# A change to a kernel

A Trainium2 kernel in raw Bass. Each change is traced through the code before it is run; then its result is given, and at the end why.

## The inputs

From the reference program:

~~~python
D_MODEL = 1024
BATCH = 1
SEQ = 256
DEPTH = 1
PLE_DIM = 256
D_POOL = 512
POOL_WINDOWS = (2, 4, 8, 16)
N_POOL_GROUPS = len(POOL_WINDOWS)
POOL_GROUP = D_POOL // N_POOL_GROUPS
D_ATTN = D_MODEL - D_POOL
N_HEADS = 8
HEAD_DIM = D_ATTN // N_HEADS
MOBA_BLOCK = 256
MOBA_TOPK = 3
Q_CHUNK = 32
NUM_BUCKETS = 32
MAX_DISTANCE = 128
D_FF = 2816
CONV_WIDTH = 3
EPS = 1e-6
D_IN = D_POOL + 3 * D_ATTN
DEPTH_2 = 2
CONV_WIDTH_2 = 512
CONV_K = 3
SWA_HEADS = 8
SWA_KV_HEADS = 2
SWA_HEAD_DIM = 64
WINDOW = 128
SWA_BLOCK = 128
GLA_HEADS = 4
GLA_DK = 64
GLA_DV = 128
GLA_GATE_RANK = 16
GLA_GATE_TAU = 16.0
GLA_CHUNK = 64
MLA_HEADS = 4
MLA_Q_RANK = 256
MLA_KV_RANK = 128
MLA_NOPE = 64
MLA_ROPE = 32
MLA_V = 128
MLA_BLOCK = 128
ROPE_THETA = 10000.0
D_FF_2 = ((-(-8 * D_MODEL // 3) + 255) // 256) * 256
ALPHA = (2.0 * DEPTH_2) ** 0.25
BETA = (8.0 * DEPTH_2) ** -0.25
LN_EPS = 1e-5
RMS_EPS = 1e-6
N_EVEN = (DEPTH_2 + 1) // 2
N_ODD = DEPTH_2 // 2
EVEN_IN = sum(EVEN_SPLITS)
def setup_inputs(seed=0):
    out = dict(first_inputs(seed))
    for name, value in second_inputs(seed + 1).items():
        if name != "x":
            out[name + "_2"] = value
    return out
def setup_inputs(seed=0):
    import zlib
    import numpy as np
    out = dict(_drawn_inputs(seed))
    spreads = {}
    factors = {'conv_b': 3.52,
     'ev_sinks_2': 8.0,
     'od_gla_w_gate_2': 3.902,
     'od_gla_b_gate_2': 8.0,
     'od_gla_norm_g_2': 8.0,
     'od_mla_q_norm_g_2': 8.0,
     'od_mla_kv_norm_g_2': 8.0}
    for name, (base, spread) in spreads.items():
        noise = np.random.default_rng([zlib.crc32(name.encode()), seed]).standard_normal(out[name].shape)
        drawn = base * np.exp(spread * noise) if base else spread * noise
        out[name] = __import__('jax').numpy.asarray(drawn.astype(out[name].dtype))
    for name, factor in factors.items():
        out[name] = (out[name] * factor).astype(out[name].dtype)
    return out
~~~

## The kernel

This version passes the check below. Parts that the changes do not touch are left out, as marked.

~~~python
from contextlib import ExitStack
import math
import numpy as np
import concourse.bass as bass
from concourse import mybir
F32 = mybir.dt.float32
F32R = mybir.dt.float32r
U8 = mybir.dt.uint8
ALU = mybir.AluOpType
ACT = mybir.ActivationFunctionType
AX_X = mybir.AxisListType.X
P = 128
SEQ = 256
D = 1024
NCH = D // P
# ... lines 16 to 23 left out
MLA_H, MLA_QK = 4, 96
NEG = -1e30
UNIT = 1024
SLOTS = 6
# ... lines 28 to 47 left out
LEVELS = (0, 1, 2, 4, 8, 16, 32, 64)
class Cursor:
    def __init__(self):
        self.n, self.turn, self.per = 0, None, 0
    def at(self, more=0):
# ... lines 53 to 55 left out
        self.turn, self.per, self.start = turn, per, self.n
# ... lines 57 to 59 left out
class Chain:
    def __init__(self, eng, sem):
        self.eng, self.sem, self.count = eng, sem, Cursor()
    def done(self, ins):
        self.count.n += 1
        return ins.then_inc(self.sem, 1)
    def settle(self):
        self.eng.wait_ge(self.sem, self.count.at())
def build(nc, d, out):
    with ExitStack() as ctx:
# ... lines 70 to 82 left out
        sq = sb("sq", [P, NCH, SEQ])
        proj = sb("proj", [P, 16, SEQ])
# ... lines 85 to 90 left out
        bias = sb("bias", [P, HEADS, 384])
        logit = sb("logit", [P, 2, 384])
        probT = sb("probT", [P, 2, 384])
        stat = sb("stat", [P, 2, 8])
        work = sb("work", [P, 17, SEQ])
        vec = sb("vec", [P, N_VEC])
        ident = sb("ident", [P, P])
        flip = sb("flip", [P, P])
        mean_w = sb("mean_w", [P, 3, P])
        wpool = sb("wpool", [P, 4, P])
        w_gate = sb("w_gate", [16, 256])
        rel = sb("rel", [BUCKETS + 1, HEADS])
        invc = sb("invc", [P, 4, 16])
        masks = sb("masks", [P, 2, 384])
        rope = sb("rope", [P, SEQ])
        gmask = sb("gmask", [P, len(LEVELS), P], U8)
        scan0 = sb("scan0", [P, SEQ])
        pt = sb("pt", [P, 2, SEQ])
        ps = ctx.enter_context(nc.psum_tensor("ps", [P, 8, 512], F32))
        scratch = nc.dram_tensor("bias_rows", (HEADS, 384), F32, kind="Internal")
        gmask_f = proj[:, 12:16, :].rearrange("p a b -> p (a b)").rearrange("p (l k) -> p l k", l=len(LEVELS))
        skew = y
        strip = work[0:BUCKETS + 1, 15:17, 0:192]
        table = work[0:HEADS, 13:15, 0:192]
        pads = work[:, 0:13, :].rearrange("p a b -> p (a b)")[:, 0:12 * (16 + SEQ)] \
            .rearrange("p (k c t) -> p k c t", k=3, c=4)
        u_pad, pad_b, pad_c = pads[:, 0], pads[:, 1], pads[:, 2]
        h_hi, h_lo = mix_hi[:, 0:2, :], mix_lo[:, 0:2, :]
        p_hi, p_lo = mix_hi[:, 2:4, :], mix_lo[:, 2:4, :]
        h_fp, gate, conv, gate_n = (proj[:, i:i + 2, :] for i in (0, 2, 4, 6))
        flat = work[:, :, :].rearrange("p a b -> p (a b)")
        att = flat[:, 0:1024].rearrange("p (a b) -> p a b", a=2)
# ... lines 123 to 129 stand in the diff
        mk = wide[:, 1024:2048].rearrange("p (h t) -> p h t", h=4)
        mv = wide[:, 2048:3072].rearrange("p (t n) -> p t n", t=2)
        swa_k = y[:, 0, :]
        gla_o = proj[:, 12:16, :].rearrange("p (a c) t -> p a (c t)", a=2)
        names = """vec_loaded consts_loaded late_loaded pool_const table_ready table_copied table_stored skew_loaded
            flip_done bias_copied split_hi_done split_done units_done sq_ready sq_summed mean_done stat_done var_ready tok_rinv_ready spread_done
            x_ready norm_hi operand_ready acc_free z_ready centred evac
            pooled pool_mixed mix_ready scores_done logits_done shift_ready probs_done probs_scaled
            probT_done probT_copied heads_done conv_done gate_act h_ready scaled
            p_hi_done p_split sig_done gate_z gate_zb softplus_done decay_ready decay_exp decayed
            level_done level_kept cross_kept gla_out gla_sq gla_copied
            mla_sq mla_normed rinv_ready mla_hi mla_split rope_done mla_evac
            act_step dve_step result_ready acc_done pool_step gate_summed rinv_copied out_stored""".split()
        S = {n: sem(n) for n in names}
        raw_loaded = [sem(f"raw_loaded_{s}") for s in range(SLOTS)]
        EV_IN, EV_EVEN, EV_ODD = 0, 14, 14 + 19
        x_loaded = [sem(f"x_loaded_{i}") for i in range(4)]
        POOL_CONSTS = 8
        level_bank = (0, 2, 6, 0, 2, 6, 6, 0)
        STATISTICS = (2, 2, 2, 2, 2, 2, 4, 8, 2, 2)
        def bank(b, a=0, n=512):
            return ps[:, b, a:a + n]
        def chunk(b, c):
            return ps[:, b, c * SEQ:c * SEQ + SEQ]
        def acc(c):
            return chunk(c // 2, c % 2)
        def pair(t, i):
            return t[:, 2 * i:2 * i + 2, :]
        def bank2(b):
            return ps[:, b, :].rearrange("p (c t) -> p c t", c=2)
        def vcol(name, c, n=1):
            at = VEC[name] + c
            return vec[:, at:at + n]
        def fp(ap):
            return ap.bitcast(F32)
        def over(ap, n):
            return ap.unsqueeze(1).to_broadcast([ap.shape[0], n, ap.shape[1]])
        def halves(t, m):
            v = t.rearrange("p (g r) -> p g r", r=2 * m)
            return v[:, :, 0:m], v[:, :, m:2 * m]
# ... lines 170 to 174 left out
        def _(sp):
# ... lines 176 to 183 left out
            with sp.Fori(1, rounds) as r:
                at = [sp.snap(r * SLOTS + s) for s in range(SLOTS)]
                for s in range(SLOTS):
                    sp.wait_ge(S["split_done"], r * SLOTS + (s - SLOTS + 1))
                    sp.dma_start(raw[:, s, :], d["stream"][bass.ds(at[s], 1)].rearrange("a p n -> p (a n)")
# ... lines 189 to 196 left out
        consts = [("rel", rel[:]), ("strip", strip), ("ident", ident[:]), ("flip", flip[:]), ("invc", invc[:])]
        late_consts = [("wpool", wpool[:]), ("masks", masks[:]), ("p", pt[:]), ("rope", rope[:]), ("gmask", gmask_f),
                       ("scan0", scan0[:]), ("w_gate", w_gate[:])]
        @block.gpsimd
        def _(pool):
            def inverse_root(i):
                n = STATISTICS[i]
                pool.wait_ge(S["var_ready"], i + 1)
                m = pool.tensor_tensor(tok_rinv[:, 0:n], tok_var[:, 0:n], minus_half[:, 0:n], ALU.pow)
                if i == 2:
                    m.then_inc(S["pool_step"], 1)
                    pool.wait_ge(S["pool_step"], 1)
                    m = pool.tensor_copy(tok_ffn[:], tok_rinv[:, 0:2])
                if i == 3:
                    m.then_inc(S["pool_step"], 1)
                    pool.wait_ge(S["pool_step"], 2)
                    m = pool.tensor_tensor(tok_rinv[:, 0:2], tok_rinv[:, 0:2], tok_ffn[:], ALU.mult)
                m.then_inc(S["tok_rinv_ready"], 1)
            pool.memset(mean_w[:, 0, :], 1.0 / D).then_inc(S["pool_const"], 1)
            pool.memset(mean_w[:, 1, :], 1.0 / 256).then_inc(S["pool_const"], 1)
            pool.memset(mean_w[:, 2, :], 1.0 / 128).then_inc(S["pool_const"], 1)
            pool.memset(minus_half[:], -0.5).then_inc(S["pool_const"], 1)
            pool.memset(pad_b[:, :, 0:16], 0.0).then_inc(S["pool_const"], 1)
            pool.memset(pad_c[:, :, 0:16], 0.0).then_inc(S["pool_const"], 1)
            pool.memset(u_pad[:, :, 0:16], 0.0).then_inc(S["pool_const"], 1)
            inverse_root(0)
            pool.wait_ge(S["table_copied"], 1)
            pool.dma_start(scratch.ap().rearrange("h (a b) -> h a b", a=2), table).then_inc(S["table_stored"], 16)
            pool.wait_ge(S["table_stored"], 16)
            pool.dma_start(skew[:], bass.AP(scratch, 0, [[1, P], [384, HEADS], [1, SEQ]])
                           ).then_inc(S["skew_loaded"], 16)
            pool.wait_ge(S["late_loaded"], 16 * len(late_consts))
# ... lines 229 to 234 stand in the diff
                if i > 2:
                    pool.wait_ge(S["decay_exp"], i - 2)
                m, g = LEVELS[min(i, 7)], gdd[:, i % 2, :]
                bl, br = halves(gb, m)
                dl, dr = halves(g, m)
                ref = bl[:, :, m - 1:m].to_broadcast(list(bl.shape))
                b, dd = quarters(gb), quarters(g)
                if i < 7:
                    pool.tensor_tensor(dl, ref, bl, ALU.subtract).then_inc(S["pool_step"], 1)
                    pool.tensor_tensor(dr, br, ref, ALU.subtract).then_inc(S["decay_ready"], 1)
                elif i == 7:
                    pool.tensor_tensor(dl, ref, bl, ALU.subtract).then_inc(S["pool_step"], 1)
                    pool.tensor_copy(dr, br).then_inc(S["decay_ready"], 1)
# ... lines 248 to 254 stand in the diff
                                       ).then_inc(S["pool_step"], 1)
                    pool.tensor_copy(dd[2], b[2]).then_inc(S["pool_step"], 1)
                    pool.tensor_tensor(dd[3], b[3], b[2][:, :, 63:64].to_broadcast(list(b[0].shape)), ALU.add
                                       ).then_inc(S["decay_ready"], 1)
                if i == inverse_root_at:
                    inverse_root(6)
            for i in range(7, len(STATISTICS)):
                inverse_root(i)
        @block.tensor
        def _(pe):
            unit, sq_count, hidden, head_count = Cursor(), Cursor(), Cursor(), Cursor()
            def take():
                pe.wait_ge(S["split_done"], unit.at(1))
                return unit.n % SLOTS
            def given(last):
                last.then_inc(S["units_done"], 1)
                unit.n += 1
            def three(o, wh, wl, xh, xl, start, stop, **kw):
                pe.matmul(o, wh, xh, start=start, stop=False, **kw)
                pe.matmul(o, wh, xl, start=False, stop=False, **kw)
                return pe.matmul(o, wl, xh, start=False, stop=stop, **kw)
            def first_chunks(o, p, operand):
                slots = (unit.n % SLOTS, (unit.n + 1) % SLOTS)
                for part in (((0,), (1,)) if operand == 0 else ((0, 1),)):
                    pe.wait_ge(S["split_done"], unit.at(part[-1] + 1))
                    for k in range(NCH):
                        if k % 2 == 0:
                            pe.wait_ge(S["norm_hi"], 4 * operand + k // 2 + 1)
                        w = slice(k * P, k * P + P)
                        for i in part:
                            s, dst = slots[i], (o, p)[i]
                            pe.matmul(dst, w_hi[:, s, w], op_hi[:, k, :], start=k == 0, stop=False)
                            pe.matmul(dst, w_lo[:, s, w], op_hi[:, k, :], start=False, stop=False)
                for k in range(NCH):
                    if k % 2 == 0:
                        pe.wait_ge(S["operand_ready"], 4 * operand + k // 2 + 1)
                    w = slice(k * P, k * P + P)
                    m = [pe.matmul(dst, w_hi[:, s, w], op_lo[:, k, :], start=False, stop=k == NCH - 1)
                         for dst, s in zip((o, p), slots)]
                for last in m:
                    given(last)
            def out_chunk(o):
                s = take()
                for k in range(NCH):
                    w = slice(k * P, k * P + P)
                    m = three(o, w_hi[:, s, w], w_lo[:, s, w], op_hi[:, k, :], op_lo[:, k, :], k == 0, k == NCH - 1)
                given(m)
            def in_chunk(xh, xl, first, last, by_bank=True, half=None):
                s = take()
                for c in range(NCH) if half is None else range(4 * half, 4 * half + 4):
                    w = slice(c * P, c * P + P)
# ... lines 306 to 311 left out
            def token_unit(n, xh, xl, k0, kn, last, s=None, col=0, banks=(4, 5)):
                s = take()
                for k in range(kn):
                    w = slice(k * n, k * n + n)
                    for t in range(2):
                        tok = slice(t * P, t * P + P)
                        o = bank(banks[t], 0, n)
# ... lines 319 to 323 left out
            def mean_over_features(b, src):
                for piece in range(1, 4):
                    z_seen[0] += 1
                    pe.wait_ge(S["z_ready"], z_seen[0])
                    for c in (2 * piece, 2 * piece + 1):
                        z = sq[:, c - 2, :] if piece == 1 else src[:, c, :]
# ... lines 330 to 340 left out
            def square_mean(b):
                def src(c):
# ... lines 343 to 345 left out
                    return sq[:, c, :]
                token_means(b, [(0, 0, [lambda c=c: src(c) for c in (0, 1, 4)])])
            sums = [0]
            def spread(places):
                spreads[0] += 1
                pe.wait_ge(S["tok_rinv_ready"], spreads[0])
                for i, (col, b, at) in enumerate(places):
                    m = pe.matmul(bank(b, at, P), tok_rinv[:, col:col + 1].to_broadcast([P, P]), ident[:],
# ... lines 354 to 392 left out
            def attention(n, q, k, v, o, fillers, mixed, between={}):
                h0 = head_count.n
                fillers = [[c if isinstance(c, tuple) else (c, None) for c in f] for f in fillers]
                order = [c for f in fillers for c, _ in f]
# ... lines 397 to 399 left out
                def scores(h):
# ... lines 401 to 403 left out
                    pe.matmul(bank(b, 0, P), q(h)[:, 0:P], k(h)[:, 0:P], start=True, stop=True)
                    pe.matmul(bank(b, P, SEQ), q(h)[:, P:SEQ], k(h), start=True, stop=True
                              ).then_inc(S["scores_done"], 1)
                def turn(h):
# ... lines 408 to 411 left out
                    for j in range(3):
                        m = pe.transpose(bank(6, j * P, P), logit[:, g % 2, j * P:j * P + P], ident[:])
# ... lines 414 to 439 left out
            def bias_tile(h):
# ... lines 441 to 444 left out
                pe.matmul(bank(h % 4, 0, P), flip[:], skew[:, h, P:SEQ], start=True, stop=True)
                pe.matmul(bank(h % 4, P, SEQ), flip[:], skew[:, h, :], start=True, stop=True
# ... lines 447 to 469 left out
            for g in range(4):
                m = pe.matmul(chunk(6 + g // 2, g % 2), wpool[:, g, :], proj[:, g, :], start=True, stop=True)
            m.then_inc(S["pool_mixed"], 1)
            pe.wait_ge(S["evac"], EV_IN + 14)
            attention(
                HEADS,
                q=lambda h: proj[h % 2 * 64:h % 2 * 64 + 64, 4 + h // 2, :],
                k=lambda h: proj[h % 2 * 64:h % 2 * 64 + 64, 8 + h // 2, :],
# ... lines 478 to 487 left out
            for c in range(NCH):
                if c >= 4:
                    pe.wait_ge(S["sig_done"], c - 3)
                if c == 0:
                    first_chunks(chunk(5, 0), chunk(6, 0), 2)
                elif c > 1:
                    out_chunk(chunk(4 + (c + 1) % 4, 0))
            for c in range(17):
                if c >= 4:
                    pe.wait_ge(S["evac"], EV_EVEN + c - 3)
                if c == 0:
                    first_chunks(chunk(0, 0), chunk(1, 0), 3)
                elif c > 1:
                    out_chunk(chunk(c % 4, 0))
            token_unit(128, op_hi, op_lo, 0, 8, True)
            pe.wait_ge(S["evac"], EV_EVEN + 19)
            attention(
                HEADS,
                q=lambda h: proj[h % 2 * 64:h % 2 * 64 + 64, 12 + h // 2, :],
                k=lambda h: swa_k[h % 2 * 64:h % 2 * 64 + 64, :],
                v=lambda h, t: vtok[:, t, h % 2 * 64:h % 2 * 64 + 64],
                o=lambda h: (h % 2 * 64, 12 + h // 2 if h % 2 == 0 else None),
                fillers=[[0], [1], [2], [(3, 0)], [(3, 1)], [(4, 0)], [(4, 1)], [(5, 0)], [(5, 1), (6, 0)], [(6, 1), 7]], mixed=lambda c: c + 9)
            mean_over_features(4, y)
            mean_square(7)
            feed_forward(4)
            mean_over_features(4, y)
            mean_square(7)
            def level(i):
                b = level_bank[i]
                if i:
                    pe.wait_ge(S["decayed"], i)
                before = [j for j in range(i) if level_bank[j] == b]
# ... lines 521 to 535 stand in the diff
                    pe.wait_ge(S["evac"], EV_ODD + c - 3)
                if c == 0:
                    first_chunks(chunk(0, 0), chunk(1, 0), 5)
                elif c > 1:
                    out_chunk(chunk(c % 4, 0))
                if c == 5:
                    pe.wait_ge(S["evac"], EV_ODD + 5)
                    for a in range(2):
                        m = pe.matmul(chunk(7, a), w_gate[:, a * P:a * P + P], proj[0:16, 2, :], start=True, stop=True)
                    m.then_inc(S["gate_z"], 1)
            pe.wait_ge(S["mla_sq"], 1)
            token_means(6, [(0, 1, [sq[:, 4, :], sq[:, 5, :]]), (2, 2, [sq[:, 6, :]])])
            pe.wait_ge(S["evac"], EV_ODD + 12)
            for i in range(4):
                token_unit(512, op_hi, op_lo, 2 * i, 2, i == 3)
                if i == 2:
                    pe.wait_ge(S["rinv_ready"], 1)
                    pe.wait_ge(S["gate_zb"], 1)
                level(i)
                if i == 0:
                    spread([(j, 6, j * P) for j in range(4)])
            level(4)
            level(5)
            s = take()
            pe.wait_ge(S["mla_split"], 1)
            pe.wait_ge(S["level_kept"], 4)
            for h in range(MLA_H):
                for k in range(2):
                    w = slice(k * 512 + h * P, k * 512 + h * P + P)
                    m = three(chunk(h // 2, h % 2), w_hi[:, s, w], w_lo[:, s, w], mix_hi[:, 4 + k, :],
                              mix_lo[:, 4 + k, :], k == 0, k == 1)
            given(m)
            level(6)
            s = take()
            pe.wait_ge(S["level_kept"], 5)
            pe.wait_ge(S["evac"], EV_ODD + 14)
            for h in range(MLA_H):
                w = slice(h * P, h * P + P)
                three(chunk(2 + h // 2, h % 2), w_hi[:, s, w], w_lo[:, s, w], mix_hi[:, 6, :], mix_lo[:, 6, :], True, True)
            for t in range(2):
                a, b = mix_hi[:, 6, t * P:t * P + P], mix_lo[:, 6, t * P:t * P + P]
                pe.matmul(bank(4 + t), a, w_hi[:, s, 512:1024], start=True, stop=False)
                pe.matmul(bank(4 + t), a, w_lo[:, s, 512:1024], start=False, stop=False)
                m = pe.matmul(bank(4 + t), b, w_hi[:, s, 512:1024], start=False, stop=True)
            given(m)
            pe.wait_ge(S["mla_evac"], 1)
            pe.wait_ge(S["rope_done"], 1)
            level(7)
            pe.wait_ge(S["mla_evac"], 3)
            def across():
# ... lines 586 to 595 stand in the diff
                for h in range(GLA_H):
                    a, r = h // 2, h % 2
                    v0, v1 = vtok[:, 0, h * P:h * P + P], vtok[:, 1, h * P:h * P + P]
                    pe.matmul(bank(2 + a, r * SEQ, P), v0, att[:, r, 2 * a * P:2 * a * P + P], start=True, stop=True)
                    pe.matmul(bank(2 + a, r * SEQ + P, P), v1, att[:, r, (2 * a + 1) * P:(2 * a + 2) * P],
                              start=True, stop=False)
                    m = pe.matmul(bank(2 + a, r * SEQ + P, P), v0, cross[:, r, a * P:a * P + P], start=False, stop=True)
                m.then_inc(S["gla_out"], 1)
            def gla_statistic():
                pe.wait_ge(S["gla_sq"], 2)
                token_means(4, [(2 * h, 2, [sq[:, h, :]]) for h in range(GLA_H)])
            attention(
                MLA_H,
                q=lambda h: mq[0:MLA_QK, h, :], k=lambda h: mk[0:MLA_QK, h, :],
                v=lambda h, t: mv[:, t, h * P:h * P + P],
                o=lambda h: (0, 16 + h if h else None),
                fillers=[[], [], [], [4], [5], [6, 7, 0, 1, 2, 3]],
                mixed=lambda c: 17 + c - 4 if c >= 4 else 22 if c < 2 else 24,
                between={0: across, 2: gla_values, 3: lambda: pe.wait_ge(S["gla_copied"], 1), 4: gla_statistic,
                         5: lambda: spread([(2 * h + t, 4 + h // 2, h % 2 * SEQ + t * P)
                                            for h in range(GLA_H) for t in range(2)])})
            mean_over_features(4, y)
            mean_square(7)
            feed_forward(6)
            mean_over_features(4, y)
            mean_square(7)
            assert unit.n == UNITS
        @block.scalar
        def _(act):
            own = Chain(act, S["act_step"])
            unit, split, head_count, hidden = (Cursor() for _ in range(4))
            def split_hi():
                s, turn = split.n % SLOTS, split.n // SLOTS
                act.wait_ge(raw_loaded[s], 16 * turn + 16 if split.turn is None else split.turn * 16 + (16 * turn + 16))
                if split.turn is not None or split.n >= SLOTS:
                    act.wait_ge(S["units_done"], split.at(1 - SLOTS))
# ... lines 632 to 637 left out
            def unit_done():
                act.wait_ge(S["units_done"], unit.at())
# ... lines 640 to 646 left out
            def squares(i, src):
                act.activation(pair(sq, i), src, ACT.Square).then_inc(S["sq_ready"], 1)
# ... lines 649 to 661 left out
            def operand_hi_plus(shift, layer):
                for i in range(4):
                    act.wait_ge(S["scaled"], seen["scaled"] + i + 1)
                    for c in (2 * i, 2 * i + 1):
                        m = act.activation(op_hi[:, c, :], sq[:, c, :], ACT.Identity, bias=vcol(shift, layer * 8 + c))
                    m.then_inc(S["norm_hi"], 1)
                seen["scaled"] += 4
            def copy_out(dst, src, func=ACT.Copy, scale=1.0):
                act.activation(dst, src, func, scale=scale).then_inc(S["evac"], 1)
# ... lines 671 to 679 left out
            def attention(n, fillers, sink=None, between={}):
                h0 = head_count.n
                for t in range(n + 2):
                    if t >= 2:
# ... lines 684 to 687 left out
                        act.activation(probT[:, g % 2, :], bank(6, 0, 384), ACT.Copy).then_inc(S["probT_copied"], 1)
                    for _ in range(fillers[t]):
# ... lines 690 to 745 left out
            for _ in range(3):
# ... lines 747 to 754 left out
            for i in range(4):
                step()
                for h in (2 * i, 2 * i + 1):
                    act.wait_ge(S["flip_done"], h + 1)
                    act.activation(bias[:, h, :], bank(h % 4, 0, 384), ACT.Copy).then_inc(S["bias_copied"], 1)
            unit_done()
            for t in range(2):
                copy_out(vtok[:, t, :], bank(4 + t), scale=tok_rinv[:, t:t + 1])
# ... lines 763 to 776 left out
            for c in range(NCH):
                step()
                unit_done()
                act.activation(sq[:, c, :], chunk(4 + (c + 1) % 4, 0), ACT.Sigmoid).then_inc(S["sig_done"], 1)
            operand_hi(x, "x_ready")
            for c in range(17):
                step()
                unit_done()
                copy_out(proj[:, c, :] if c < 16 else swa_k, chunk(c % 4, 0))
            step()
            unit_done()
            for t in range(2):
                copy_out(vtok[:, t, 0:P], bank(4 + t, 0, P))
# ... lines 790 to 795 left out
            def decay(i):
                act.wait_ge(S["decay_ready"], i)
                if i > 2:
                    act.wait_ge(S["decayed"], i - 2)
                act.activation(gee[:, i % 2, :], gdd[:, i % 2, :], ACT.Exp, scale=1.0 / GLA_TAU
                               ).then_inc(S["decay_exp"], 1)
            places = (8, 9, 10, 11, 2, 0, 1, 3, 4, 5, 6, 7)
            for c in range(12):
                step()
                unit_done()
                copy_out(proj[:, places[c], :], chunk(c % 4, 0), ACT.Silu if c < 4 else ACT.Copy,
                         0.125 if c in (8, 9) else 1.0)
                if c == 6:
                    act.wait_ge(S["gate_zb"], 1)
                    own.done(act.activation(ge, gd, ACT.Abs))
                    own.settle()
                    own.done(act.activation(ge, ge, ACT.Exp, scale=-1.0))
                    own.settle()
                    act.activation(ge, ge, ACT.Ln, bias=1.0).then_inc(S["softplus_done"], 1)
                if c == 8:
                    act.wait_ge(S["evac"], EV_ODD + 8)
                    own.done(act.activation(sq[:, 4:6, :], proj[:, 0:2, :], ACT.Square))
                    act.activation(sq[:, 6, :], proj[:, 3, :], ACT.Square).then_inc(S["mla_sq"], 1)
# ... lines 819 to 827 left out
            for t in range(2):
                copy_out(vtok[:, t, :], bank(4 + t))
# ... lines 830 to 842 left out
            for b in range(2):
                m = act.activation(mv[:, b, :], bank(4 + b), ACT.Copy)
            m.then_inc(S["mla_evac"], 1)
            def gla_leaves():
                act.wait_ge(S["gla_out"], 1)
                for a in range(2):
                    act.activation(pair(sq, a), bank2(2 + a), ACT.Square).then_inc(S["gla_sq"], 1)
                for a in range(2):
                    m = act.activation(gla_o[:, a, :], bank(2 + a), ACT.Copy)
# ... lines 852 to 859 left out
        def _(dve):
            own = Chain(dve, S["dve_step"])
            unit, split, stats, hidden, head_count, ln = (Cursor() for _ in range(6))
            hi_n, means, acc_n, scaled_n = [0], [0], [0], [0]
            def split_lo():
                s = split.n % SLOTS
                dve.wait_ge(S["split_hi_done"], split.at(1))
# ... lines 867 to 873 left out
            def unit_done():
                dve.wait_ge(S["units_done"], unit.at())
            def chained(ins):
                own.done(ins)
                own.settle()
# ... lines 879 to 885 left out
            def sum_squares(half):
# ... lines 887 to 889 left out
                m = dve.tensor_tensor(pair(sq, i), pair(sq, i), pair(sq, i + 1), ALU.add)
                if half:
                    chained(m)
                    m = dve.tensor_tensor(sq[:, 4, :], sq[:, 4, :], sq[:, 5, :], ALU.add)
                m.then_inc(S["sq_summed"], 1)
            sq_seen = [0]
            def hand_statistic(b, eps, deferred=False):
# ... lines 897 to 901 left out
                mean = bank(b, 0, n)
# ... lines 903 to 922 left out
            def post_norm(gain, operand=None, deferred=False):
# ... lines 924 to 929 left out
                own.done(leave(0))
                sum_squares(1)
                for b in (1, 2):
                    own.done(leave(b))
# ... lines 934 to 949 left out
            def layer_norm(gain, shift, layer, final=False):
                for b in range(4):
                    acc_complete(b)
                    m = dve.scalar_tensor_tensor(pair(y, b), pair(x, b), ALPHA, bank2(b), ALU.mult, ALU.add)
                    if b < 2:
                        own.done(m)
                    else:
                        m.then_inc(S["z_ready"], 1)
                    if b == 1:
                        own.settle()
                        dve.tensor_tensor(pair(sq, 0), pair(y, 0), pair(y, 1), ALU.add).then_inc(S["z_ready"], 1)
# ... lines 961 to 972 left out
                for c in range(NCH):
                    own.done(dve.tensor_scalar(y[:, c, :], y[:, c, :], vcol(gain, layer * 8 + c), None, ALU.mult))
                own.settle()
                dve.wait_ge(S["spread_done"], stats.n)
                r = over(chunk(7, 1), 2)
                def piece(i):
                    dve.tensor_tensor(pair(sq, i), pair(y, i), r, ALU.mult).then_inc(S["scaled"], 1)
                    scaled_n[0] += 1
                def rest(c):
                    return dve.scalar_tensor_tensor(op_lo[:, c, :], sq[:, c, :], vcol(shift, layer * 8 + c),
                                                    fp(op_hi[:, c, :]), ALU.add, ALU.subtract)
                def shifted(i):
                    for c in (2 * i, 2 * i + 1):
                        m = dve.tensor_scalar(x[:, c, :], sq[:, c, :], vcol(shift, layer * 8 + c), None, ALU.add)
# ... lines 987 to 992 left out
                else:
                    with_lo(piece, rest)
                    for i in range(4):
                        own.done(shifted(i))
                    own.settle()
# ... lines 998 to 1001 left out
            def logits(g, tile, scale, sink):
# ... lines 1003 to 1006 left out
                dve.scalar_tensor_tensor(logit[:, r, :], bank(4 + r, 0, 384), scale, tile, ALU.mult, ALU.add
                                         ).then_inc(S["logits_done"], 1)
                dve.wait_ge(S["logits_done"], g + 1)
                own.done(dve.reduce_max(stat[:, r, 0:1], logit[:, r, 0:P], AX_X))
# ... lines 1011 to 1016 left out
            def normalise(g, sink):
# ... lines 1018 to 1022 left out
                own.done(dve.tensor_scalar(logit[:, r, 0:P], logit[:, r, 0:P], stat[:, r, 4:5], None, ALU.mult))
                dve.tensor_scalar(logit[:, r, P:384], logit[:, r, P:384], stat[:, r, 5:6], None, ALU.mult
                                  ).then_inc(S["probs_scaled"], 1)
            def attention(n, tile, scale, fillers, per_chunk, sink=None, between={}):
                h0 = head_count.n
                for t in range(n + 2):
# ... lines 1029 to 1037 left out
                    for _ in range(fillers[t]):
# ... lines 1039 to 1047 left out
            def feed_forward(convolve, late=0):
                j0 = hidden.n
                skip = [late]
                def wcol(at, j):
                    return vec[:, bass.ds(j + (VEC["conv_w"] + at), 1)] if not isinstance(j, int) else \
                        vec[:, j + VEC["conv_w"] + at:j + VEC["conv_w"] + at + 1]
# ... lines 1054 to 1082 left out
                with dve.Fori(0, turns) as i:
                    unit.enter(i, 6)
                    split.enter(i, 6)
                    own.count.enter(i, per)
# ... lines 1087 to 1092 left out
                    own.count.leave(turns)
# ... lines 1094 to 1105 left out
            for _ in range(3):
                split_lo()
            for c in range(16):
# ... lines 1109 to 1118 left out
                if c < 12:
                    unit_done()
                    dve.tensor_tensor(u_pad[:, c, 16:] if c < 4 else proj[:, c, :], chunk(c % 4, 0), rinv[:, 0:SEQ],
# ... lines 1122 to 1130 left out
                if c == 7:
                    sums = [pad_b, pad_c, pad_b, pad_c]
                    for g in range(4):
                        own.done(dve.scalar_tensor_tensor(proj[:, g, :], sums[g][:, g, 16:], 0.5 ** (g + 1),
                                                          u_pad[:, g, 16:], ALU.mult, ALU.subtract))
                    own.settle()
                    for g in range(4):
                        own.done(dve.tensor_tensor(proj[:, g, 0:16], sums[g][:, g, 16:32], invc[:, g, :], ALU.mult))
                    own.settle()
                    dve.tensor_tensor(proj[:, 0:4, 0:16], proj[:, 0:4, 0:16], u_pad[:, :, 16:32], ALU.subtract
# ... lines 1141 to 1154 left out
            for c in range(NCH):
                step()
                dve.wait_ge(S["sig_done"], c + 1)
                chained(dve.tensor_tensor(sq[:, c, :], sq[:, c, :], acc(c), ALU.mult))
                m = dve.tensor_tensor(x[:, c, :], x[:, c, :], sq[:, c, :], ALU.add)
                if c % 2:
                    m.then_inc(S["x_ready"], 1)
            for i in range(4):
                lo_piece(i, x)
            for c in range(18):
                step()
                if c == 13:
                    dve.wait_ge(S["evac"], EV_EVEN + 12)
                    z = proj[:, 4:8, :]
                    chained(dve.tensor_tensor(z, z, proj[:, 8:12, :], ALU.mult))
                if c == 14:
                    for tap in (2, 1, 0):
                        for g in range(4):
                            w = vcol("ev_conv_w", 4 * tap + g)
                            if tap == 2:
                                m = dve.tensor_scalar(sq[:, g, :], z[:, g, :], w, None, ALU.mult)
                            else:
                                a = 2 - tap
                                m = dve.scalar_tensor_tensor(sq[:, g, a:], z[:, g, 0:SEQ - a], w, sq[:, g, a:],
                                                             ALU.mult, ALU.add)
                            own.done(m)
                        own.settle()
                if c == 15:
                    chained(dve.tensor_tensor(sq[:, 0:4, :], sq[:, 0:4, :], proj[:, 0:4, :], ALU.mult))
                if c == 16:
                    put_mix(0, 4, sq[:, 0:4, :])
            attention(HEADS, lambda h: masks[:, 1, :], DH ** -0.5, [1, 1, 1, 0, 1, 0, 1, 0, 1, 2], 2,
                      sink=lambda h: h // 2 + 4 * (h % 2))
            layer_norm("ln_mix_g", "ln_mix_b", 0)
            feed_forward(False)
# ... lines 1190 to 1211 stand in the diff
            lo_q, hi_q = slice(64, 96), slice(96, 128)
# ... lines 1213 to 1218 stand in the diff
                    dve.wait_ge(S["gate_z"], 1)
                    own.done(dve.tensor_scalar(gd[:, 0:SEQ], chunk(7, 0), vcol("b_gate", 0), None, ALU.add))
                    dve.tensor_scalar(gd[:, SEQ:512], chunk(7, 1), vcol("b_gate", 1), None, ALU.add
                                      ).then_inc(S["gate_zb"], 1)
                if c == 7:
                    own.done(dve.tensor_tensor(turned_k[:, 0, :], proj[lo_q, 2, :], cos, ALU.mult))
                    chained(dve.tensor_tensor(turned_k[:, 1, :], proj[hi_q, 2, :], sin, ALU.mult))
# ... lines 1226 to 1231 stand in the diff
                    dve.tensor_tensor_scan(gb[:, SEQ:512], scan0[:], gd[:, SEQ:512], 0.0, ALU.mult, ALU.add
                                           ).then_inc(S["gate_summed"], 1)
            hand_statistic(6, RMS_EPS)
            dve.wait_ge(S["evac"], EV_ODD + 12)
            for i in range(1, 7):
                if i < 5:
                    step()
                decayed(i, LEVELS[i])
                if i > 1:
                    keep(i - 2)
                if i == 2:
                    dve.wait_ge(S["spread_done"], stats.n)
                    dve.tensor_copy(rinv[:], bank(6)).then_inc(S["rinv_ready"], 1)
                    dve.wait_ge(S["rinv_ready"], 1)
                    for j in range(2):
                        own.done(dve.scalar_tensor_tensor(y[:, j, :], proj[:, j, :], vcol("q_g", j), rinv[:, 0:SEQ],
                                                          ALU.mult, ALU.mult))
                    dve.scalar_tensor_tensor(y[:, 2, :], proj[:, 3, :], vcol("kv_g", 0), rinv[:, SEQ:512],
                                             ALU.mult, ALU.mult).then_inc(S["mla_normed"], 1)
                if i == 4:
                    dve.wait_ge(S["mla_hi"], 1)
                    dve.tensor_tensor(mix_lo[:, 4:7, :], y[:, 0:3, :], fp(mix_hi[:, 4:7, :]), ALU.subtract
                                      ).then_inc(S["mla_split"], 1)
            step()
            decayed(7, LEVELS[7])
            keep(5)
            turned = sq[lo_q, 4:8, :]
            unit_done()
            for b in range(2):
                own.done(dve.tensor_tensor(mq[lo_q, 2 * b:2 * b + 2, :],
                                           ps[lo_q, b, :].rearrange("p (c t) -> p c t", c=2), over(cos, 2), ALU.mult))
                own.done(dve.tensor_tensor(turned[:, 2 * b:2 * b + 2, :],
                                           ps[hi_q, b, :].rearrange("p (c t) -> p c t", c=2), over(sin, 2), ALU.mult))
            own.settle()
            dve.tensor_tensor(mq[lo_q, :, :], mq[lo_q, :, :], turned, ALU.add).then_inc(S["rope_done"], 1)
            step()
            keep(6)
            decayed(8, 128)
# ... lines 1270 to 1277 stand in the diff
                for a in range(2):
                    o, gr = gla_o[:, a, :], proj[:, 8 + 2 * a:10 + 2 * a, :].rearrange("p c t -> p (c t)")
                    chained(dve.scalar_tensor_tensor(o, o, vcol("gla_g", 0), bank(4 + a), ALU.mult, ALU.mult))
                    chained(dve.tensor_tensor(o, o, gr, ALU.mult))
                    put_mix(2 * a, 2, o.rearrange("p (c t) -> p c t", c=2))
            attention(MLA_H, lambda h: masks[:, 0, :], MLA_QK ** -0.5, [0, 0, 0, 1, 1, 6], 1,
                      between={0: keep_across, 4: lambda: hand_statistic(4, RMS_EPS), 5: gla_norm_and_gate})
            layer_norm("ln_mix_g", "ln_mix_b", 1)
            feed_forward(False, late=2)
            layer_norm("ln_ffn_g", "ln_ffn_b", 1, final=True)
            assert unit.n == UNITS and split.n == UNITS, (unit.n, split.n)
def units_of(w, per_chunk):
    k, n = w.shape
    t = w.reshape(k // P, P, n // P, P)
    if per_chunk == "out":
        return t.transpose(2, 1, 0, 3).reshape(n // P, P, k)
    return t.transpose(0, 1, 2, 3).reshape(k // P, P, n)
def token_units(w):
    k, n = w.shape
    per = UNIT // n
    return w.reshape(k // P // per, per, P, n).transpose(0, 2, 1, 3).reshape(-1, P, UNIT)
def feed_forward_units(w_gate, w_up, w_down):
    g, u, dn = units_of(w_gate, "out"), units_of(w_up, "out"), units_of(w_down, "in")
    order = [g[0], u[0], g[1], u[1]]
    for j in range(2, NFF):
        order += [dn[j - 2], g[j], u[j]]
    return np.stack(order + [dn[NFF - 2], dn[NFF - 1]])
def stream_of(i):
    zero = lambda k, n: np.zeros((k, n), np.float32)
    w = i["w_in"][0]
    parts = [units_of(w[:, 0:1536], "out"), token_units(w[:, 1536:]), units_of(i["w_out"][0], "in"),
             feed_forward_units(i["w_up"][0][:, :D_FF], i["w_up"][0][:, D_FF:], i["w_down"][0]),
             units_of(i["w_ple"][0], "in"), units_of(i["w_ple_gate"][0], "out")]
# ... lines 1311 to 1317 left out
    gq, gk, gv, low, gr, cq, ckv, kr = np.split(w, np.cumsum([256, 256, 512, 16, 512, 256, 128])[:7], axis=1)
    turned = lambda t: np.concatenate([t[:, 16:], t[:, :16]], 1)
    misc = np.concatenate([low, zero(D, 48), kr, turned(kr)], 1)
    parts += [units_of(np.concatenate([gr, misc, cq, ckv, gq, gk], 1), "out"), token_units(gv)]
# ... lines 1322 to 1324 left out
    kk = [np.concatenate([ukv[:, h * 192:h * 192 + 64], zero(P, 64)], 1) for h in range(MLA_H)]
    vv = [ukv[:, h * 192 + 64:h * 192 + 192] for h in range(MLA_H)]
    parts += [np.concatenate([q[:P], q[P:]], 1)[None], np.concatenate(kk + vv, 1)[None],
# ... lines 1328 to 1341 left out
def constants():
# ... lines 1343 to 1357 left out
    gmask = [(s == t)] + [(s // (2 * m) == t // (2 * m)) & (s % (2 * m) < m) & (t % (2 * m) >= m) for m in LEVELS[1:]]
# ... lines 1359 to 1364 left out
    return {"strip": strip.reshape(BUCKETS + 1, 2, 192), "flip": np.eye(P)[::-1], "ident": np.eye(P),
            "invc": np.tile(invc[None], (P, 1, 1)), "masks": np.stack([causal, window], 1), "rope": rope,
            "gmask": np.stack(gmask, 1),
# ... lines 1368 to 1392 left out
~~~

## The check

Each version is built for the chip and then run in the instruction-level simulator with its race detector on. The run must end, and the outputs must be finite and agree with the reference within bounds. A version can fail by a data race, a semaphore race, a deadlock, NaN or inf, wrong values, a read of memory that it has not written, or a refusal by the build. The simulator fills memory that was never written with NaN and refuses most reads of bytes that still belong to an earlier tile.

## Change 1, to the kernel above

~~~diff
--- before.py
+++ after.py
@@ -123,7 +123,8 @@
         gb, gd, ge = flat[:, 1024:1536], flat[:, 1536:2048], flat[:, 2048:2560]
         gdd = proj[:, 12:16, :].rearrange("p (a c) t -> p a (c t)", a=2)
         gee = flat[:, 1536:2560].rearrange("p (a b) -> p a b", a=2)
-        gqk = flat[:, 2560:3584].rearrange("p (a b) -> p a b", a=2)
+        gk = flat[:, 2560:3584].rearrange("p (i b) -> p i b", i=2)
+        gq = [v.rearrange("p b (h k) -> p b h k", h=2) for v in (sq[:, 0:4, :], y[:, 4:8, :])]
         cross = flat[:, 3584:4096].rearrange("p (a b) -> p a b", a=2)
         wide = bias[:, :, :].rearrange("p a b -> p (a b)")
         mq = wide[:, 0:1024].rearrange("p (h t) -> p h t", h=4)
@@ -229,6 +230,7 @@
             pool.tensor_copy(gmask[:], gmask_f).then_inc(S["pool_const"], 1)
             for i in range(1, 6):
                 inverse_root(i)
+            pool.memset(gk, 0.0).then_inc(S["pool_step"], 1)
             pool.wait_ge(S["gate_summed"], 1)
             inverse_root_at = 2
             for i in range(1, 9):
@@ -248,7 +250,7 @@
                 else:
                     pool.tensor_tensor(dd[0], b[0][:, :, 63:64].to_broadcast(list(b[0].shape)), b[0], ALU.subtract
                                        ).then_inc(S["pool_step"], 1)
-                    pool.wait_ge(S["pool_step"], 2 + 8)
+                    pool.wait_ge(S["pool_step"], 3 + 8)
                     pool.tensor_tensor(dd[0], dd[0], b[1][:, :, 63:64].to_broadcast(list(b[0].shape)), ALU.add
                                        ).then_inc(S["pool_step"], 1)
                     pool.tensor_tensor(dd[1], b[1][:, :, 63:64].to_broadcast(list(b[0].shape)), b[1], ALU.subtract
@@ -521,15 +523,16 @@
                 if before:
                     pe.wait_ge(S["level_kept"], before[-1] + 1)
                 for a in range(2):
-                    for h in range(2):
-                        r = slice(h * 64, h * 64 + 64)
-                        for t in range(2):
-                            if i:
-                                at = a * SEQ + t * P
-                                kk = qq = gqk[r, i % 2, at:at + P]
-                            else:
-                                kk, qq = proj[r, 6 + a, t * P:t * P + P], proj[r, 4 + a, t * P:t * P + P]
-                            mm = pe.matmul(bank(b + h, (2 * a + t) * P, P), kk, qq, start=True, stop=True)
+                    for t in range(2):
+                        at = a * SEQ + t * P
+                        if i:
+                            mm = pe.matmul(bank(b + a, t * SEQ, SEQ), gk[:, i % 2, at:at + P],
+                                           gq[i % 2][:, 2 * a + t, :, :], start=True, stop=True)
+                            continue
+                        for h in range(2):
+                            r = slice(h * 64, h * 64 + 64)
+                            mm = pe.matmul(bank(b + a, t * SEQ + h * P, P), proj[r, 6 + a, t * P:t * P + P],
+                                           proj[r, 4 + a, t * P:t * P + P], start=True, stop=True)
                 mm.then_inc(S["level_done"], 1)
             for c in range(12):
                 if c >= 4:
@@ -586,10 +589,8 @@
                 pe.wait_ge(S["decayed"], 8)
                 pe.wait_ge(S["level_kept"], 7)
                 for a in range(2):
-                    for h in range(2):
-                        r = slice(h * 64, h * 64 + 64)
-                        m = pe.matmul(bank(6 + h, a * P, P), gqk[r, 0, a * SEQ:a * SEQ + P],
-                                      gqk[r, 0, a * SEQ + P:a * SEQ + SEQ], start=True, stop=True)
+                    m = pe.matmul(bank(6, a * SEQ, SEQ), gk[:, 0, a * SEQ:a * SEQ + P], gq[0][:, 2 * a + 1, :, :],
+                                  start=True, stop=True)
                 m.then_inc(S["level_done"], 1)
             def gla_values():
                 pe.wait_ge(S["cross_kept"], 1)
@@ -1190,22 +1191,38 @@
             layer_norm("ln_ffn_g", "ln_ffn_b", 0)
             def decayed(i, m):
                 dve.wait_ge(S["decay_exp"], i)
+                if i == 1:
+                    own.settle()
+                    dve.wait_ge(S["pool_step"], 3)
                 if i > 2:
                     dve.wait_ge(S["level_done"], i - 1)
-                dst = gqk[:, i % 2 if m <= 64 else 0, :]
-                (ol, orr), (el, er) = halves(dst, m), halves(gee[:, i % 2, :], m)
+                e = gee[:, i % 2, :]
+                (ol, _), (el, _) = halves(gk[:, i % 2, :], m), halves(e, m)
                 kl, _ = halves(proj[:, 6:8, :].rearrange("p a t -> p (a t)"), m)
-                _, qr = halves(proj[:, 4:6, :].rearrange("p a t -> p (a t)"), m)
                 own.done(dve.tensor_tensor(ol, el, kl, ALU.mult))
-                dve.tensor_tensor(orr, er, qr, ALU.mult).then_inc(S["decayed"], 1)
+                queries = proj[:, 4:6, :].rearrange("p a t -> p (a t)")
+                for h in range(2):
+                    r = slice(h * 64, h * 64 + 64)
+                    if m <= 64:
+                        dst = gq[i % 2][r, :, h, :].rearrange("p b (g k) -> p b g k", k=2 * m)[:, :, :, m:2 * m]
+                        er, qr = (v[r, :].rearrange("p (b g k) -> p b g k", b=4, k=2 * m)[:, :, :, m:2 * m]
+                                  for v in (e, queries))
+                    else:
+                        dst = gq[i % 2][r, :, h, :].rearrange("p (a t) k -> p a t k", t=2)[:, :, 1, :]
+                        er, qr = (v[r, :].rearrange("p (a t k) -> p a t k", a=2, t=2)[:, :, 1, :] for v in (e, queries))
+                    m_ = dve.tensor_tensor(dst, er, qr, ALU.mult)
+                    if h == 0:
+                        own.done(m_)
+                m_.then_inc(S["decayed"], 1)
             def keep(i):
                 dve.wait_ge(S["level_done"], i + 1)
                 if i:
                     dve.wait_ge(S["level_kept"], i)
-                mask = gmask[:, i, :].unsqueeze(1).to_broadcast([P, 4, P])
+                mask = gmask[:, i, :].unsqueeze(1).unsqueeze(1).to_broadcast([P, 2, 2, P])
+                into = att[:, :, :].rearrange("p h (a t k) -> p a t h k", a=2, t=2)
                 for r in range(2):
-                    m = dve.copy_predicated(att[:, r, :].rearrange("p (a k) -> p a k", a=4), mask,
-                                            bank(level_bank[i] + r).rearrange("p (a k) -> p a k", a=4))
+                    m = dve.copy_predicated(into[:, r], mask,
+                                            bank(level_bank[i] + r).rearrange("p (t h k) -> p t h k", t=2, h=2))
                     if r == 0:
                         own.done(m)
                 m.then_inc(S["level_kept"], 1)
@@ -1213,6 +1230,7 @@
             cos, sin = rope[lo_q, :], rope[hi_q, :]
             turned_k = y[lo_q, 4:7, :]
             own.done(dve.memset(att, 0.0))
+            own.done(dve.memset(gq[0], 0.0))
             for c in range(12):
                 step()
                 if c == 6:
@@ -1226,6 +1244,8 @@
                     chained(dve.tensor_tensor(turned_k[:, 2, :], turned_k[:, 0, :], turned_k[:, 1, :], ALU.add))
                     own.done(dve.tensor_copy(mk[lo_q, :, :], over(turned_k[:, 2, :], 4)))
                 if c == 8:
+                    own.settle()
+                    own.done(dve.memset(gq[1], 0.0))
                     dve.wait_ge(S["softplus_done"], 1)
                     chained(dve.scalar_tensor_tensor(gd, gd, 0.0, ge, ALU.min, ALU.subtract))
                     own.done(dve.tensor_tensor_scan(gb[:, 0:SEQ], scan0[:], gd[:, 0:SEQ], 0.0, ALU.mult, ALU.add))
@@ -1270,8 +1290,8 @@
             keep(7)
             def keep_across():
                 dve.wait_ge(S["level_done"], 9)
-                own.done(dve.tensor_copy(cross[:, 0, :], bank(6, 0, SEQ)))
-                dve.tensor_copy(cross[:, 1, :], bank(7, 0, SEQ)).then_inc(S["cross_kept"], 1)
+                dve.tensor_copy(cross[:, :, :].rearrange("p h (a k) -> p a h k", a=2),
+                                bank(6).rearrange("p (a h k) -> p a h k", a=2, h=2)).then_inc(S["cross_kept"], 1)
             def gla_norm_and_gate():
                 dve.wait_ge(S["spread_done"], stats.n)
                 dve.wait_ge(S["gla_copied"], 1)
~~~

### Trace

1. Hunks in order.
- Views: `gqk` becomes `gk` (`flat[:, 2560:3584]`, [P,2,512]); new `gq[0]` = `sq[:, 0:4, :]`, `gq[1]` = `y[:, 4:8, :]`, each [P,4,2,128].
- Pool: adds `memset(gk, 0.0)` with `pool_step` +1 after `inverse_root(5)`.
- Pool: the wait `2 + 8` becomes `3 + 8`.
- PE `level`: for i>0 one 128-row matmul per (a,t) into `bank(b+a, t*256, 256)`; level 0 keeps 64-row matmuls, now into `bank(b+a, t*256+h*128, 128)`.
- PE `across`: two matmuls into bank 6, bank 7 dropped.
- DVE `decayed`: at i==1 `own.settle()` and `pool_step >= 3`; keys go to `gk`, queries per head to `gq`.
- DVE `keep`: four-dimensional mask and destination.
- DVE: `memset(gq[0])` after `memset(att)`.
- DVE: at c==8 `own.settle()`, `memset(gq[1])`.
- DVE `keep_across`: one copy from bank 6.

2. `pool_step` count. `inverse_root(2)` gives 1, `inverse_root(3)` gives 2, the memset gives 3. Trips i=1..7 add one each (10), and the first instruction of i=8 gives 11 = `3 + 8`. That agrees. The DVE wait for 3 could also be met by the increment of trip 1 (value 4 in program order). The Trainium skill, "GPSIMD Engine Reference", states that each Q7 core starts the next instruction only after its share of the previous one, so trip 1 cannot complete on all cores before the memset has. The count closes.

3. Does the Pool memset of `gk` collide with earlier users of `work`? Columns 2560:3584 are work rows 10 to 13, which overlap `pads` (0:3264) and `table` (rows 13:15). The memset follows `inverse_root(5)`, whose wait is `var_ready >= 6`. With `STATISTICS` index 6 being the MLA statistic, index 5 belongs to `layer_norm("ln_ffn_g", "ln_ffn_b", 0)`. DVE raises it long after the pooling stage, and Pool itself waited on `table_stored`. Whether the feed-forward uses `work` is in lines left out; the printed views `h_fp, gate, conv, gate_n` lie in `proj`. The first DVE write to `gk` waits `pool_step >= 3`. No overlap with `att` (0:1024), `gb`, `gd`, `ge` (up to 2560) or `cross` (from 3584).

4. `memset(gq[0])` writes `sq[:, 0:4]`. The last readers are in the preceding `layer_norm`: DVE `rest` and `shifted`, ended by `own.settle()`, and ACT `operand_hi_plus`, which reads `sq[:, c, :]` and raises `norm_hi`. `rest(c)` reads `op_hi[:, c, :]` written by that ACT instruction, so DVE must have waited on it; `with_lo` itself is left out. In the odd section ACT writes `sq[:, 4:7]` only, until `gla_leaves` writes `pair(sq, a)` after `gla_out`. PE raises `gla_out` after `across`, the last reader of `gq[0]`. Disjoint or ordered throughout.

5. `memset(gq[1])` writes `y[:, 4:8]`, which holds `turned_k = y[lo_q, 4:7]`. At c==7 `own.done(tensor_copy(mk, turned_k[:, 2]))` is the last read, and the `own.settle()` at c==8 precedes the memset. MLA normalisation writes `y[:, 0:3]` only. The first write in `decayed(1)` to `gq[1]` follows `own.settle()`, which covers both memsets. The next `layer_norm` rewrites `y` after the attention, later than level 7's reads. Closed by the two settles.

6. `decayed` slots. i=1 uses slot 1, i=2 slot 0, and i=3 slot 1 after `level_done >= 2` (levels 0 and 1 done). i=8 uses slot 0 after `level_done >= 7` (level 6 done). Consecutive calls write opposite slots. `decayed` rises on the h=1 instruction, the last on an in-order queue. For m=1 the destination is [64,4,64,1]; for m=128 it is [64,2,128]. `er` and `qr` start on the same partition, 0 or 64.

7. Values for i>0. `gk` right halves and `gq` left halves now hold zeros or finite leftovers from earlier levels. `gmask` keeps only key-in-left, query-in-right pairs, both freshly written. For head h, the rows of the other head in `gq[:, b, h, :]` stay zero, so the 128-row contraction yields one head; `gk` is finite thanks to the memset. Output layout is bank a, (t,h,k). `keep` reads `bank(level_bank[i] + r)` as (t,h,k) into `into[:, r]`, r being a, landing in `att[:, h, (2a+t)*128]`, which `gla_values` reads. `across` writes (a,h,k) in bank 6, and `keep_across` maps it to `cross[:, h, a*128]`. The indices agree. Each matmul has `start=True, stop=True` on its own columns and stays within 512 columns of one bank.

8. Level 0 by hand, b=0. Order of issue: a=0,t=0,h=0 reads partitions 0:64 and writes bank 0 columns 0:128; h=1 reads partitions 64:128 and writes bank 0 columns 128:256; t=1 repeats at 256:384 and 384:512; a=1 does the same in bank 1. Each output covers all 128 PSUM partitions. In the old code h=0 wrote bank b and h=1 bank b+1, so the two row tiles never shared a bank. Can the two row tiles now write one bank together? The Trainium skill, "TensorE: Matmul & The Clock Gate", states that the row tile follows the operands' start partition and that matmuls in distinct row groups run concurrently, starting a few nanoseconds apart. So tile (0,0) and tile (64,0) overlap in time. The Trainium skill, "PSUM — Partial Sum Buffer", states that different row tiles may not access one bank at once, that software must synchronise them, and that such writes of one tiling mode into one bank and quadrant raise the collision error. Between the h=0 and h=1 matmuls stands no wait and no increment; only the last `mm` carries `level_done`. Program order of start and end does not separate them in time. This is a PSUM bank conflict, present on every schedule, at `level(0)`.

9. Remaining places. `across` no longer writes bank 7, which removes an access. Bank 6 was written over columns 0:256 and now over 0:512; its prior reader `keep(6)` is covered by `level_kept >= 7`. Level banks still come in the pairs (0,1), (2,3), (6,7), so the `before` waits hold. The broadcast mask has three free dimensions with two zero steps; the Trainium skill does not say whether `copy_predicated` limits that. No SBUF or PSUM space is added. No wait was removed, and the new waits point only at earlier work, so no cycle forms.

10. Weighing. Counts, aliases and layouts close in steps 2 to 7. The one fault that follows from the printed lines is step 8: back-to-back matmuls from row tiles 0 and 64 into the same PSUM bank in `level(0)`, unsynchronised and certain. A refusal of the four-dimensional `copy_predicated` would come earlier but has no rule behind it. The forecast is a data race in the form of a PSUM bank conflict.

Verdict before the run: it fails with a data race (chance of passing: 33 in 100).

### Result

The version failed with a data race.

~~~text
PsumBankConflict: PSUM bank conflict (core 0): PE WRITE(ps) and the earlier PE WRITE(ps) both use PSUM bank 0, partitions 0-31, and nothing orders them: the earlier instruction is PE instruction #5086 and engine PE is only synchronized with PE instructions through #5067. PSUM collision: two Tensor Engine matmuls from different row tiles (stationary operands at SBUF partitions 0 and 64, tiling mode 64x128) write the same PSUM bank quadrant (partitions 0-127 and 0-127) without ordering. The PE array runs different row tiles of one tiling mode concurrently; on trn2 this is NRT error 1004 (PSUM_COLLISION) at 4 or more fp32 columns per matmul and silently wrong sums at 1-2 columns.
Prior Instruction I-3393 :  PE Matmult out=[dt.float32@ps_set:[[4096, 128], [1, 128]]] in=[dt.float32@proj_set+1024:[[4096, 64], [1, 128]], dt.float32@proj_set+1536:[[4096, 64], [1, 128]]] start_tensor_calc=True stop_tensor_calc=True tile_size=(64, 128) tile_position=(0, 0) 
Current Instruction I-3394 :  PE Matmult out=[dt.float32@ps_set+128:[[4096, 128], [1, 128]]] in=[dt.float32@proj_set+263168:[[4096, 64], [1, 128]], dt.float32@proj_set+263680:[[4096, 64], [1, 128]]] start_tensor_calc=True stop_tensor_calc=True tile_size=(64, 128) tile_position=(64, 0) 
~~~

## Trying a fix

Step 8 already found this. I-3393 (tile_position (0, 0), `ps_set`) and I-3394 ((64, 0), `ps_set+128`) are the h=0 and h=1 matmuls of `level(0)` at a=0, t=0, both into bank 0. The cure is a bank per head, with `keep(0)` reading that layout.

~~~diff
--- before.py
+++ after.py
@@ -532,5 +532,5 @@
                         for h in range(2):
                             r = slice(h * 64, h * 64 + 64)
-                            mm = pe.matmul(bank(b + a, t * SEQ + h * P, P), proj[r, 6 + a, t * P:t * P + P],
+                            mm = pe.matmul(bank(b + h, (2 * a + t) * P, P), proj[r, 6 + a, t * P:t * P + P],
                                            proj[r, 4 + a, t * P:t * P + P], start=True, stop=True)
                 mm.then_inc(S["level_done"], 1)
@@ -1222,5 +1222,5 @@
                 into = att[:, :, :].rearrange("p h (a t k) -> p a t h k", a=2, t=2)
                 for r in range(2):
-                    m = dve.copy_predicated(into[:, r], mask,
+                    m = dve.copy_predicated(into[:, r] if i else into[:, :, :, r, :], mask,
                                             bank(level_bank[i] + r).rearrange("p (t h k) -> p t h k", t=2, h=2))
                     if r == 0:
~~~

In `level(0)` row tile 0 writes only bank 0 and row tile 64 only bank 1. Each bank is then laid out as (a, t, k), which `keep(0)` copies to `att[:, r]` in the same order, with the same mask. Later levels use one 128-row tile and keep their layout. No count or space changes. What remains is a fault hidden behind this early stop, such as an alias in left-out lines or the predicated copy's broadcast mask; both seem unlikely. Chance of passing: 82 in 100.

The patched version passed the check.

The run confirms that one bank per head at level 0 passes with `keep(0)` reading the matching layout; it was not run on a chip. The patch cures the fault: the two row tiles no longer share a bank. It adds no wait and gives up only the change's new level-0 layout, keeping the 128-row matmuls of the later levels and `across`. Waits between the two row tiles would be another mend, at the price of their overlap.

## Why change 1 failed

The deciding rule is in the message and in the Trainium skill, "PSUM — Partial Sum Buffer": different row tiles may not access one bank at once, and software must separate them. The old code wrote `bank(b + h, ...)`, one bank per row tile, and that protected it.

A chip would be harmed too: that page gives error 1004 at 4 or more fp32 columns per matmul, and these write 128.

The trace in hindsight. Step 8 decided it, naming the pair, the bank, the columns and the rule; the patched version then passed.

Step 2's count (1, 2, 3, then 10, then 11) recomputes. Steps 3 and 4 rested partly on left-out lines: the feed-forward's use of `work`, and `with_lo`. The first run reached I-3394, so the build accepted the four-dimensional `copy_predicated` doubted in steps 9 and 10. The patched version keeps the memsets, waits and i>0 layouts of steps 2 to 7, so the simulator raises nothing there; on a chip they are not run. The trace named no second fault, and none showed.

To carry over. When a change moves the PSUM outputs of matmuls whose operands start at different partitions (here 0 and 64), list the bank each row tile writes. Two row tiles writing one bank and quadrant with nothing ordering them can collide, even at disjoint columns.
